# A change to a kernel

A Trainium2 kernel in raw Bass. Each change is traced through the code before it is run; then its result is given, and at the end why.

## The inputs

From the reference program:

~~~python
D_MODEL = 1024
BATCH = 1
SEQ = 512
DEPTH = 1
HG_HEADS = 8
HG_DK = 128
HG_DV = 128
HG_CHUNK = 64
RET_HEADS = 4
RET_DK = 256
RET_DV = 512
RET_CHUNK = 128
ROPE_BASE = 10000.0
PEER_HEADS = 8
PEER_NKEYS = 128
PEER_N_EXPERTS = PEER_NKEYS * PEER_NKEYS
PEER_QDIM = 256
PEER_HALF = PEER_QDIM // 2
PEER_TOPK = 16
PEER_BLOCK = 128
NORM_EPS = 1e-6
IN_SIZES = (HG_HEADS * HG_DK, HG_HEADS * HG_DK, HG_HEADS * HG_DV, HG_HEADS * HG_DV,
            RET_HEADS * RET_DK, RET_HEADS * RET_DK, RET_HEADS * RET_DV, RET_HEADS * RET_DV,
            D_MODEL, D_MODEL)
IN_WIDTH = (2 * HG_HEADS * HG_DK + 2 * HG_HEADS * HG_DV + 2 * RET_HEADS * RET_DK
            + 2 * RET_HEADS * RET_DV + 2 * D_MODEL)
CHUNK = 64
Q_BLOCK = 128
MIX = D_MODEL
W_LRU = MIX // 2
LRU_BLOCKS = 8
LRU_BW = W_LRU // LRU_BLOCKS
LRU_C = 8.0
CONV_A = 4
SB_HEADS = 4
SB_DH = MIX // 4 // SB_HEADS
SB_W = SB_HEADS * SB_DH
DF_HEADS = 4
DF_DV = MIX // 4 // DF_HEADS
DF_DQK = DF_DV // 2
CONV_FF = 3
def setup_inputs(seed=0):
    out = dict(first_inputs(seed))
    for name, value in second_inputs(seed + 1).items():
        if name != "x":
            out[name + "_2"] = value
    return out
def setup_inputs(seed=0):
    import zlib
    import numpy as np
    out = dict(_drawn_inputs(seed))
    spreads = {}
    factors = {'hg_norm_w': 3.133,
     'norm1_g_2': 3.236,
     'conv_a_b_2': 8.264,
     'b_rgate_2': 35.489,
     'b_igate_2': 33.208,
     'lam_k1_2': 8.0,
     'subln_g_2': 28.252,
     'norm2_g_2': 11.278,
     'conv_ff_b_2': 23.251,
     'final_g_2': 22.973}
    for name, (base, spread) in spreads.items():
        noise = np.random.default_rng([zlib.crc32(name.encode()), seed]).standard_normal(out[name].shape)
        drawn = base * np.exp(spread * noise) if base else spread * noise
        out[name] = __import__('jax').numpy.asarray(drawn.astype(out[name].dtype))
    for name, factor in factors.items():
        out[name] = (out[name] * factor).astype(out[name].dtype)
    return out
~~~

## The kernel

This version passes the check below. Parts that the changes do not touch are left out, as marked.

~~~python
import numpy as np
import concourse.bass as bass
from concourse import mybir
F32 = mybir.dt.float32
F32R = mybir.dt.float32r
U32 = mybir.dt.uint32
ACT = mybir.ActivationFunctionType
ALU = mybir.AluOpType
AX = mybir.AxisListType
P = 128
D = 1024
T = 512
KT = D // P
TT = T // P
DB = TT - 1
DT = DB * P
EPS = 1e-6
HG_HEADS, HG_DK = 8, 128
RET_HEADS, RET_DK, RET_DV = 4, 256, 512
PEER_HEADS, TOPK, NKEYS = 8, 16, 128
CHOICES = PEER_HEADS * TOPK
# ... lines 22 to 36 stand in the diff
CHUNKS = CHOICES // CHUNK
HELD_ROWS = 4
LRU_TILES = 4
SB_HEADS, SB_DH = 4, 64
DF_HEADS, DF_DV, DF_DQK = 4, 64, 32
FF = 2816
FF_TILES = FF // P
PLAIN_BANK = (0, 1, 5, 6, 0, 1)
UP_RING = (0, 1, 5, 6)
LAM_INIT = 0.8 - 0.6 * float(np.exp(-0.3 * 0))
LEVELS = [0, 64, 32, 16, 8, 4, 2, 1]
VEC = {}
_at = 0
for _name, _n in (("norm_mix", 8), ("bounds", 16), ("hg_norm", 8), ("norm_ffn", 8), ("final", 8),
                  ("norm1", 8), ("conv_a_w", 16), ("conv_a_b", 4), ("b_r", 4), ("b_i", 4), ("lam", 4),
                  ("subln", 1), ("norm2", 8), ("conv_ff_w", 3 * 2 * FF_TILES), ("conv_ff_b", 2 * FF_TILES),
                  ("final2", 8), ("lam_qk", 128)):
    VEC[_name] = (_at, _n)
    _at += _n
N_VEC = _at
TAB = {}
_at = 0
for _name, _n in (("identity", 128), ("later", 128), ("earlier", 128), ("halves", 128), ("iota16", 16), ("iota128", 128),
                  ("cos", 512), ("sin", 512), ("decay", RET_HEADS * 512), ("scan_keep", 512), ("distance", 512), ("levels", 8 * 128)):
# ... lines 61 to 67 left out
RAW = 4
FIRST_SUMS = 5
def sums_of_unit(u):
    n = UNITS - 1 - FIRST_SUMS
    return range(max(u - FIRST_SUMS, 0) * CHOICES // n, min(max(u + 1 - FIRST_SUMS, 0) * CHOICES // n, CHOICES))
# ... lines 73 to 78 left out
    def due(self, sem, n=1, back=0):
        self.base[sem.name] = self.base.get(sem.name, 0) + n
        value = least = self.base[sem.name] - back
        for reg, deltas, first in self.loops:
            step = deltas.get(sem.name, 0)
            if step:
                value = value + reg * step
                least += step * first
        assert least >= 0 or isinstance(value, int), sem.name
        return max(value, 0) if isinstance(value, int) else value
    def once(self, body, *args):
        before = dict(self.base)
# ... lines 91 to 105 left out
def build(nc, x, weights, vectors, tables, keys, lru_gates, out):
    top = nc.sbuf_base + (-nc.sbuf_base) % 64
    limit = nc.sbuf_usable_end
    def place(name, shape, at, dtype=F32):
        size = int(np.prod(shape[1:])) * 4
        assert top + at + size <= limit, (name, top + at + size, limit)
        return nc.alloc_sbuf_tensor_at(name, shape, dtype, offset=top + at)
    KB = 1024
# ... lines 114 to 120 left out
    SMALL = 80 * KB
# ... lines 122 to 132 left out
    A0 = TAB0 + 4 * TAB["cos"][0]
# ... lines 134 to 161 left out
    rvh = place("ret_head_v", [P, TT, RET_DV], X0)
    decay = place("decay", [P, RET_HEADS, T], X0 + 8 * KB)
    oh_hi = place("o_hg_hi", [P, 8, T], A0, F32R)
    oh_lo = place("o_hg_lo", [P, 8, T], X0, F32R)
    ga = place("gate_a", [P, 8, T], A0 + 16 * KB)
    gb = place("gate_b", [P, 8, T], A0 + 32 * KB)
    or_hi = place("o_ret_hi", [P, TT, RET_HEADS, T], A0 + 48 * KB, F32R)
    or_lo = place("o_ret_lo", [P, 16, T], W0, F32R)
    m_hi = place("merged_hi", [P, 8, T], A0 + 16 * KB, F32R)
    m_lo = place("merged_lo", [P, 8, T], A0 + 32 * KB, F32R)
    act_out_s = place("act_out_stage", [P, 2, T], A0)
    scores = place("scores", [P, TT, 16, NKEYS], A0 + 24 * KB)
    sub_keys = place("sub_keys", [P, 16, NKEYS], A0 + 56 * KB)
    peer_q = place("peer_q", [P, 16, T], A0 + 64 * KB)
    cand = place("cand", [P, PEER_HEADS, CANDS], SMALL + 2 * KB)
    place_f = place("place_f", [P, 4, CHOICES], SMALL + 6 * KB)
    low_f = place("low_f", [P, CHOICES], SMALL + 8 * KB)
    pick = place("pick", [P, CHOICES, TOPK], SMALL + 2 * KB)
    S1 = A0 + 96 * KB
    top_s = place("top_s", [P, 16, TOPK], S1)
    top_u = place("top_u", [P, 16, TOPK], S1 + KB, U32)
    best_s = place("best_s", [P, PEER_HEADS, TOPK], S1 + 3 * KB)
    best_u = place("best_u", [P, CHOICES], S1 + 3 * KB + 512, U32)
# ... lines 185 to 191 stand in the diff
    g_in = place("gates_in", [P, 2 * AHEAD, DT], A0 + 24 * KB)
    expert_w = place("expert_w", [P, KEY_SLOTS, DT], A0 + 36 * KB)
    v_raw = place("v_raw", [P, RAW, 1024], 32 * KB)
    ew_hi = place("ew_hi", [P, KEY_SLOTS, T], A0 + 64 * KB, F32R)
    ew_lo = place("ew_lo", [P, KEY_SLOTS, T], A0 + 72 * KB, F32R)
    v_hi = place("v_hi", [P, 2, 1024], A0 + 4 * KB, F32R)
    v_lo = place("v_lo", [P, 2, 1024], A0 + 12 * KB, F32R)
    summed = place("token_sums", [P, 1024], A0 + 20 * KB)
    late_slots = [place(f"v_rows{4 + n}", [P, 1024], at * KB) for n, at in enumerate((48, 52, 56, 60))]
    row_slot = [place(f"v_rows{n}", [P, 1024], A0 + at * KB) for n, at in enumerate((44, 48, 52, 56))] + late_slots
    row_w = place("row_weights", [P, CHOICES], S1 + 3 * KB)
    v_row = place("v_row_of_choice", [P, CHOICES], S1 + 2 * KB, U32)
    act_row = place("act_of_choice", [P, CHOICES], S1 + 4 * KB, U32)
    row_act = place("row_acts", [P, CHOICES], S1 + 4 * KB + 512)
    in2 = place("in2", [P, 16, T], A0)
    val2 = place("val2", [P, TT, 512], A0 + 32 * KB)
    mix_hi = place("mix_hi", [P, 8, T], A0 + 40 * KB, F32R)
    mix_lo = place("mix_lo", [P, 8, T], A0 + 56 * KB, F32R)
    B0 = A0 + 72 * KB
    lru_w = place("lru_w", [P, 8, P], B0)
    lru_y = [place(f"lru_y{n}", [P, T], B0 + (4 + 2 * n) * KB) for n in range(LRU_TILES)]
    lru_r, lru_t, lru_a, lru_root_s = ([place(f"lru_{name}{n}", [P, T], B0 + (at + 2 * n) * KB) for n in range(2)]
                                       for name, at in (("r", 12), ("t", 26), ("a", 30), ("root", 34)))
# ... lines 215 to 242 left out
    gates = nc.dram_tensor("gates", (NKEYS, NKEYS, DT), F32, kind="Internal").ap()
# ... lines 244 to 250 left out
    rows_ready, row_summed, v_hi_ready = (sem(n) for n in ("rows_ready", "row_summed", "v_hi_ready"))
# ... lines 252 to 259 left out
    gates_cleared, out_done = (sem(n) for n in ("gates_cleared", "out_done"))
    gates_added = [sem(f"gates_added{n}") for n in range(DB)]
# ... lines 262 to 281 left out
    dve_step, consts_set, h_ready, bounds_shifted, f_done = (sem(n) for n in (
        "dve_step", "consts_set", "h_ready", "bounds_shifted", "f_done"))
# ... lines 284 to 321 left out
    CONV_BANK = (7, 6, 0, 1)
# ... lines 323 to 344 left out
    def _(sp):
# ... lines 346 to 351 left out
            def four(i):
                for s in range(RAW):
                    load(i * RAW + (first + s), s)
            c.repeat(n // RAW, four)
        def opening(i):
            for s in range(RAW):
                sp.dma_start(resid[:, 2 * s:2 * s + 2, :], x[:, 2 * s:2 * s + 2, :]).then_inc(x_part[s], 16)
                load(i * RAW + s, s)
        copies = iter([(g, half, pair) for g in range(NKEYS // GROUP) for half in range(2) for pair in range(GROUP // 2)])
        def copy_values():
            g, half, pair = next(copies)
            tile = weights[START["experts"] + g * (2 * GROUP) + GROUP + half * (GROUP // 2) + pair, :, :]
            key = g * GROUP + 2 * pair
            sp.dma_start(values[key:key + 2, :, half, :].rearrange("e p n -> p e n"),
                         tile.rearrange("p (e n) -> p e n", e=2)).then_inc(values_copied, 16)
        c.once(opening, 0)
        sp.dma_start(tab[:], tables[:, 0:TAB["cos"][0]]).then_inc(tab_in, 16)
        sp.dma_start(masks[:].rearrange("p l n -> p (l n)"), tables[:, TAB["levels"][0]:TAB["levels"][0] + len(LEVELS) * P]).then_inc(masks_keys_lru_in, 16)
        sp.dma_start(scan_keep[:], tables[:, TAB["scan_keep"][0]:TAB["scan_keep"][0] + T]).then_inc(masks_keys_lru_in, 16)
        early = [*range(RAW, START["w_hg"])]
        for name, n in (("rg", 16), ("w_hg", 8), ("w_ret", 16), ("w_out", 8), ("peer_q", 16)):
            early += range(START[name], START[name] + n)
        for n, tile in enumerate(early):
# ... lines 375 to 384 stand in the diff
        def first_layer(g):
            def four(i):
                for s in range(RAW):
                    load(g * (2 * GROUP) + (i * RAW + (START["experts"] + s)), s)
            c.repeat(GROUP // RAW, four)
        c.repeat(NKEYS // GROUP, first_layer)
        def load_unit(g, i, u, first):
            sp.wait_ge(weighted, c.due(weighted, 2, back=2 * AHEAD))
            for e in range(2):
                key, slot = i * (2 * AHEAD) + (g * GROUP + 2 * u + e), 2 * u + e
                sp.dma_start(act_in[:, slot, :], acts[bass.ds(key, 1), :, 0:DT].rearrange("a p n -> (a p) n")).then_inc(key_in[u], 16)
                sp.dma_start(g_in[:, slot, :], gates[bass.ds(key, 1), :, :].rearrange("a k t -> (a k) t")).then_inc(key_in[u], 16)
            if first and u >= AHEAD // 2:
                sp.wait_ge(tile_done, VALUES)
            sp.wait_ge(split_done, c.due(split_done, 2, back=RAW if first and u < AHEAD // 2 else 2 * AHEAD))
            for half in range(2):
                tile = i * AHEAD + (START["experts"] + g * (2 * GROUP) + GROUP + half * (GROUP // 2) + u)
                sp.dma_start(raw_slot(2 * u + half), weights[bass.ds(tile, 1), :, :].rearrange("a p n -> (a p) n")).then_inc(raw_loaded[u], 16)
        for n in range(DB):
            sp.wait_ge(gates_added[n], 16 * CHOICES)
        for g in range(NKEYS // GROUP):
            for p in range(2):
                sp.wait_ge(act_spilled[p], c.due(act_spilled[p], 16 * GROUP // 2))
# ... lines 408 to 427 left out
        sp.wait_ge(final_done, 4)
        store(2, 4)
        sp.wait_ge(last_by_pool, KT // 2 + 3)
        store(7, 8)
        sp.wait_ge(final_done, 5)
        store(4, 5)
        sp.wait_ge(out_done, 16 * 5)
    @block.gpsimd
    def _(pool):
        c = Count(pool, pool_passed)
        one_col = ones[:, 0:1]
        pool.wait_ge(consts_set, 2)
        def split(slot, held=2):
            pair = slot % 2
            pool.wait_ge(raw_loaded[slot], c.due(raw_loaded[slot], 16))
            pool.wait_ge(tile_done, c.due(tile_done, 1, back=held))
            nc.gpsimd.tensor_tensor(w_hi[:, pair, :], w_raw[:, slot, :], one_col.to_broadcast((P, 1024)), ALU.mult).then_inc(hi_split, 1)
            pool.wait_ge(hi_split, c.due(hi_split))
            nc.gpsimd.tensor_tensor(w_lo[:, pair, :], w_raw[:, slot, :], f32(w_hi[:, pair, :]), ALU.subtract).then_inc(split_done, 1)
            pool.wait_ge(split_done, c.due(split_done))
        def four(i):
            for s in range(RAW):
                split(s)
# ... lines 451 to 459 stand in the diff
                    in_=gate_of[:, n, j:j + 1], in_offset=None).then_inc(gates_added[n], 16)
        pool.wait_ge(gates_cleared, 16 * CLEARS)
        for n in range(DB):
            add_gates(n)
        value_rows = values.rearrange("e p half n -> (e p) (half n)")
        act_words = acts.rearrange("e p (t one) -> (e p t) one", one=1)
        def fetch_rows(j):
            if j >= ROW_SLOTS:
                pool.wait_ge(row_summed, j - j % 2 - ROW_SLOTS + 2)
            pool.indirect_dma_start(
                out=row_slot[j % ROW_SLOTS][:], out_offset=None, in_=value_rows,
# ... lines 471 to 482 stand in the diff
        for p in range(2):
            pool.wait_ge(act_spilled[p], 16 * NKEYS // 2)
        fetch_acts(0)
        for j in range(HELD_ROWS, CHUNK):
            fetch_rows(j)
        for n in range(1, CHUNKS):
            fetch_acts(n)
            for j in range(n * CHUNK, n * CHUNK + CHUNK):
                fetch_rows(j)
        for s in range(RAW):
            c.due(raw_loaded[s], 16 * 2 * NKEYS // RAW)
        c.due(tile_done, 2 * NKEYS)
        tile = START["experts"] + 2 * NKEYS
        pool.wait_ge(split_done, c.due(split_done, 2 * NKEYS))
        c.repeat((START["out_2"] - tile) // RAW, four)
        def held_split(p):
            slot = 2 + p
            hi, lo = w_held[p]
            pool.wait_ge(raw_loaded[slot], c.due(raw_loaded[slot], 16))
            c.due(tile_done)
            if p == 0:
                pool.wait_ge(sb_z_done, TT * SB_HEADS)
                pool.wait_ge(df_p_ready, TT * 3 + 2)
# ... lines 506 to 525 left out
        for j in range(0, KT, 2):
            pool.wait_ge(last_by_act, j + 2)
            nc.gpsimd.tensor_tensor(last_sq[:, j, :], last_sq[:, j, :], last_sq[:, j + 1, :], ALU.add).then_inc(last_by_pool, 1)
# ... lines 529 to 533 left out
    def _(pe):
# ... lines 535 to 642 left out
        pe.wait_ge(consts_set, 2)
# ... lines 644 to 650 left out
        def tile_part(p, acc, part):
            if part == 0:
                pe.wait_ge(acc_read_act, c.due(acc_read_act, 1, back=2))
                pe.wait_ge(split_done, c.due(split_done))
            for k in (2 * part, 2 * part + 1):
                col = slice(k * P, (k + 1) * P)
                ins = three(acc, w_hi[:, p, col], w_lo[:, p, col], h_hi[:, k, :], h_lo[:, k, :], k == 0, k == KT - 1)
            if part == 3:
# ... lines 659 to 767 left out
                    if k == KT - 1:
                        pe.wait_ge(merged, c.due(merged, 0))
                    col = slice(k * P, (k + 1) * P)
                    ins = three(bank[0][:], w_hi[:, 0, col], w_lo[:, 0, col], m_hi[:, k, :], m_lo[:, k, :], k == 0, k == KT - 1)
                ins.then_inc(tile_done, 1)
        pe.wait_ge(acc_read_dve, c.due(acc_read_dve, 0, back=1))
        fresh_fm(16, 4, 0, acc_read_act)
        settle()
        pe.wait_ge(masks_keys_lru_in, 48)
        for tt in range(TT):
            pe.wait_ge(score_read, c.due(score_read, 4, back=8))
            for n in range(16):
                ins = mm(score_bank(tt, n // 4)[:, n % 4 * P:n % 4 * P + P], peer_q[:, n, tt * P:tt * P + P], sub_keys[:, n, :],
                         start=n % 4 == 0, stop=n % 4 == 3)
            ins.then_inc(score_done, 1)
        pe.wait_ge(score_read, c.due(score_read, 0, back=4))
        def first_layer(i):
            for n in range(RAW):
                hi, lo = value_slot(n)
                pe.wait_ge(acc_read_act, c.due(acc_read_act, 1, back=2))
                pe.wait_ge(split_done, c.due(split_done))
                for k in range(KT):
                    col = slice(k * P, (k + 1) * P)
                    ins = three(bank[n % 2][:], hi[:, col], lo[:, col], h_hi[:, k, :], h_lo[:, k, :], k == 0, k == KT - 1)
# ... lines 792 to 798 stand in the diff
        def second_layer(first, last):
            for q in range(2):
                for half in range(2):
                    pe.wait_ge(split_done, c.due(split_done))
                    hi, lo = value_slot(q * 2 + half)
                    ends = last and q == 1
                    for e in range(2):
                        if half == 0:
                            pe.wait_ge(ew_ready, c.due(ew_ready))
                        for m in range(4):
                            if first and q == half == e == 0 and m == 1:
                                pe.wait_ge(acc_read_act, c.due(acc_read_act, 0))
                            col = slice(e * 512 + m * P, e * 512 + m * P + P)
                            ins = three(bank[half * 4 + m][:, 0:DT], hi[:, col], lo[:, col],
                                        ew_hi[:, q * 2 + e, 0:DT], ew_lo[:, q * 2 + e, 0:DT],
                                        first and q == 0 and e == 0, ends and e == 1)
                            if ends and half == e == 1:
                                ins = turn_sums(4 + m)
                                if m < 3:
                                    ins.then_inc(bank_summed, 1)
                    if ends and half == 0:
                        pe.wait_ge(row_summed, CHOICES)
                        for m in range(4):
# ... lines 822 to 919 left out
        def late_part(n, parts):
            acc = bank[4 if n == 1 else 5]
            for part in parts:
                if part == 0:
# ... lines 924 to 928 left out
                for k in (2 * part, 2 * part + 1):
# ... lines 930 to 932 left out
                if part == 3:
                    ins.then_inc(tile_done, 1)
        def filler(h, first, end):
            for part in range(first, end):
                late_part(3 + 3 * h + part // 4, (part % 4,))
# ... lines 938 to 1086 left out
        pe.wait_ge(acc_read_dve, c.due(acc_read_dve, 0, back=1))
# ... lines 1088 to 1101 left out
        pe.wait_ge(ff_ready, c.due(ff_ready, 0, back=1))
        pe.wait_ge(acc_read_act, c.due(acc_read_act, 0))
        pe.wait_ge(acc_read_dve, c.due(acc_read_dve, 0, back=2))
# ... lines 1105 to 1126 left out
    def _(act):
# ... lines 1128 to 1171 left out
        act.wait_ge(consts_set, 1)
# ... lines 1173 to 1197 left out
        def far_decays(i, e):
# ... lines 1199 to 1203 left out
            for n, (j, bias) in enumerate(((1, None), (2, total[1]), (3, skip[:]), (2, None), (3, total[2]), (3, None))):
                extra = {} if bias is None else {"bias": bias}
# ... lines 1206 to 1243 left out
        for tt in range(TT):
# ... lines 1245 to 1343 left out
        for tt in range(TT):
# ... lines 1345 to 1358 left out
        for key in range(NKEYS - 2):
# ... lines 1360 to 1362 left out
            if key % CHOICE_TILES == SHARES_AT and key // CHOICE_TILES < TT:
# ... lines 1364 to 1369 left out
        def key_hi(key):
            act.wait_ge(weighted, key + 1)
            fn(ew_hi[:, key % KEY_SLOTS, 0:DT], expert_w[:, key % KEY_SLOTS, :], ACT.Copy).then_inc(ew_hi_ready, 1)
# ... lines 1373 to 1415 left out
        act.wait_ge(plain_read, c.due(plain_read, 6, back=2))
# ... lines 1417 to 1591 left out
    def _(dve):
        c = Count(dve, dve_passed)
        ve = nc.vector
# ... lines 1595 to 1597 left out
        def pair(hi, lo, value, done):
            ve.tensor_copy(hi, value).then_inc(dve_step, 1)
            dve.wait_ge(dve_step, c.due(dve_step))
            tt_(lo, value, f32(hi), ALU.subtract).then_inc(done, 1)
            dve.wait_ge(done, c.due(done))
        def square_added(k, slot=0, at=2):
            dve.wait_ge(sq_staged, c.due(sq_staged))
            if k:
                tt_(sq[:, slot, :], sq[:, slot, :], bank[at + k % 2][:], ALU.add).then_inc(sq_added, 1)
# ... lines 1607 to 1618 left out
                tt_(where(u), bank[PLAIN_BANK[u]][:], rstd[:], ALU.mult).then_inc(plain_read, 1)
            def scale(k):
                stt(bank[2 + k % 3][:], resid[:, k, :], gain(k), bank[7][:], ALU.mult, ALU.mult).then_inc(norm_scaled, 1)
            for u in range(plain - 2):
                evict(u)
            if between:
                between()
            dve.wait_ge(rstd_spread, c.due(rstd_spread))
            for k in range(3):
                scale(k)
            evict(plain - 2)
            dve.wait_ge(h_ready, c.due(h_ready, KT))
            for k in range(KT):
                dve.wait_ge(norm_hi, c.due(norm_hi))
                tt_(h_lo[:, k, :], bank[2 + k % 3][:], f32(h_hi[:, k, :]), ALU.subtract).then_inc(h_ready, 1)
                dve.wait_ge(h_ready, c.due(h_ready))
                if k + 3 < KT:
                    scale(k + 3)
                if k == 3:
                    evict(plain - 1)
            dve.wait_ge(norm_scaled, c.due(norm_scaled, KT))
            dve.wait_ge(plain_read, c.due(plain_read, plain))
        ve.memset(eps[:], EPS).then_inc(consts_set, 1)
# ... lines 1642 to 1647 stand in the diff
        dve.wait_ge(dve_step, c.due(dve_step))
        tt_(tiny[:, 0:8], b0, tiny[:, 16:24], ALU.subtract).then_inc(dve_step, 1)
        dve.wait_ge(dve_step, c.due(dve_step))
        tt_(tiny[:, 8:16], b1, tiny[:, 16:24], ALU.subtract).then_inc(bounds_shifted, 1)
        dve.wait_ge(bounds_shifted, c.due(bounds_shifted))
        for k in range(KT):
            plain_low(k, v("norm_mix", k))
            square_added(k)
        tt_(gains[:, 8:16], v("final", 0, 8), v("final", 0, 8), ALU.mult).then_inc(dve_step, 1)
        dve.wait_ge(dve_step, c.due(dve_step))
        ts(gains[:, 8:16], gains[:, 8:16], EPS, None, ALU.add).then_inc(gains_ready, 1)
        ve.memset(gains[:, 16:17], EPS * EPS).then_inc(gains_ready, 1)
        tt_(gains[:, 0:8], v("final", 0, 8), v("norm1", 0, 8), ALU.mult).then_inc(dve_step, 1)
        dve.wait_ge(dve_step, c.due(dve_step))
        normed_parts(lambda k: v("norm_mix", k), 4, lambda u: hk[:, u, :])
        dve.wait_ge(tab_in, c.due(tab_in, 16))
        dve.wait_ge(bounds_exp, c.due(bounds_exp))
        tt_(tiny[:, 16:24], tiny[:, 0:8], tiny[:, 8:16], ALU.add).then_inc(dve_step, 1)
        dve.wait_ge(dve_step, c.due(dve_step))
        ve.reciprocal(tiny[:, 16:24], tiny[:, 16:24]).then_inc(dve_step, 1)
        dve.wait_ge(dve_step, c.due(dve_step))
        tt_(tiny[:, 24:32], tiny[:, 0:8], tiny[:, 16:24], ALU.mult).then_inc(dve_step, 1)
        dve.wait_ge(dve_step, c.due(dve_step))
        ts(tiny[:, 32:40], tiny[:, 24:32], -1.0, 1.0, ALU.mult, ALU.add).then_inc(dve_step, 1)
        dve.wait_ge(dve_step, c.due(dve_step))
        dve.wait_ge(acc_read_act, c.due(acc_read_act, 8))
        for h in range(HG_HEADS):
            ts(hb[:, h, :], hk[:, h, :], tiny[:, 32 + h:33 + h], tiny[:, 24 + h:25 + h], ALU.mult, ALU.add).then_inc(dve_step, 1)
            dve.wait_ge(dve_step, c.due(dve_step))
        ts(hk[:], hb[:], -1.0, 1.0, ALU.mult, ALU.add).then_inc(f_done, 1)
# ... lines 1678 to 1680 left out
        def scan(h):
            ve.tensor_tensor_scan(one(hb, h), scan_keep[:], one(hb, h), 0.0, ALU.mult, ALU.add).then_inc(decay_done, 1)
# ... lines 1683 to 1721 left out
        def far_start(i, e):
            tiles = one(hb, i).rearrange("p (j n) -> p j n", n=P)
            tt_(e, tiles[:, 0:3, P - 1:P].to_broadcast((P, 3, P)), tiles[:, 0:3, :], ALU.subtract).then_inc(far_e_ready, 1)
            tt_(skip[:], tiles[:, 1, P - 1:P], tiles[:, 2, P - 1:P], ALU.add).then_inc(far_e_ready, 1)
# ... lines 1726 to 1763 left out
        def turned_by_position(i):
            dve.wait_ge(ret_s_done, c.due(ret_s_done, 0))
            cos, sin = cos_sin[:, 0, :], cos_sin[:, 1, :]
            for n, (src, dst) in enumerate(((rq, rot_q), (rk, rot_k))):
                x1, x2 = one(src, i * 2), one(src, i * 2 + 1)
                for m, (f1, f2, op) in enumerate(((cos, sin, ALU.subtract), (sin, cos, ALU.add))):
# ... lines 1770 to 1772 left out
                    done = rot_ready if n == m == 1 else dve_step
                    tt_(dst[:, m, :], rtmp[:, 0, :], rtmp[:, 1, :], op).then_inc(done, 1)
                    dve.wait_ge(done, c.due(done))
        def ret_head(i, last=False):
# ... lines 1777 to 1788 left out
            for m in range(4):
                o = rv[:, m, bass.ds(i * RET_DV, T)]
                done = normed if m == 3 else dve_step
                tt_(o, o, bank[6][:], ALU.mult).then_inc(done, 1)
# ... lines 1793 to 1800 left out
                gain = vec[:, bass.ds(n + VEC["hg_norm"][0], 1)]
                stt(one(hq_, n), one(hq_, n), gain, tmp[:, p, :], ALU.mult, ALU.mult).then_inc(normed, 1)
                dve.wait_ge(normed, c.due(normed))
        c.once(hg_norm, 0)
        dve.wait_ge(cos_distance_in, 32)
        turned_by_position(0)
        c.loop(1, HG_HEADS // 2, hg_norm)
        c.once(ret_head, 0)
        c.loop(1, RET_HEADS - 1, ret_head)
        c.once(ret_head, RET_HEADS - 1, True)
        def gate(p, o, hi, lo):
            dve.wait_ge(silu_done, c.due(silu_done))
            c.alone()
            tt_(bank[p][:], o, bank[p][:], ALU.mult).then_inc(gate_product, 1)
            dve.wait_ge(gate_hi, c.due(gate_hi))
            c.alone()
            tt_(lo, bank[p][:], f32(hi), ALU.subtract).then_inc(gated, 1)
            dve.wait_ge(gated, c.due(gated))
        def hg_gate(i):
            for p in range(2):
                n = i * 2 + p
                gate(p, one(hq_, n), one(oh_hi, n), one(oh_lo, n))
        def ret_gate(h):
# ... lines 1824 to 1829 stand in the diff
            for p in range(2):
                dve.wait_ge(tile_done, c.due(tile_done))
                g = one(ga, i * 2 + p)
                tt_(g, g, bank[p][:], ALU.mult).then_inc(acc_read_dve, 1)
                dve.wait_ge(acc_read_dve, c.due(acc_read_dve))
        c.repeat(4, branch_hg)
        c.base[tile_done.name] = START["w_ret"]
        def merge(i):
            for p in range(2):
                n = i * 2 + p
                dve.wait_ge(tile_done, c.due(tile_done, 2))
                tt_(bank[p][:], one(gb, n), bank[p][:], ALU.mult).then_inc(dve_step, 1)
                dve.wait_ge(dve_step, c.due(dve_step))
                tt_(bank[p][:], one(ga, n), bank[p][:], ALU.add).then_inc(merge_summed, 1)
                dve.wait_ge(merge_hi, c.due(merge_hi))
                c.alone()
# ... lines 1846 to 1852 stand in the diff
            dve.wait_ge(acc_read_dve, c.due(acc_read_dve))
        for k in range(KT):
            if k % 2 == 0:
                dve.wait_ge(x_part[k // 2], 32)
            to_residual(k, bank[k % 2])
            plain_low(k, v("norm_ffn", k))
            square_added(k)
        normed_parts(lambda k: v("norm_ffn", k), 4, lambda u: peer_q[:, u, :])
        lam, u, z, z2, s = v("lam", 0, 4), tiny[:, 0:4], tiny[:, 4:8], tiny[:, 8:12], tiny[:, 12:16]
        ts(z, lam, -1.0, None, ALU.mult).then_inc(dve_step, 1)
        dve.wait_ge(dve_step, c.due(dve_step))
        tt_(z, z, lam, ALU.min).then_inc(lam_by_dve, 1)
        dve.wait_ge(lam_by_dve, c.due(lam_by_dve))
        dve.wait_ge(lam_by_act, c.due(lam_by_act))
        ts(z2, u, 2.0, None, ALU.add).then_inc(dve_step, 1)
        dve.wait_ge(dve_step, c.due(dve_step))
        ve.reciprocal(z2, z2).then_inc(dve_step, 1)
        dve.wait_ge(dve_step, c.due(dve_step))
        tt_(z, u, z2, ALU.mult).then_inc(dve_step, 1)
        dve.wait_ge(dve_step, c.due(dve_step))
        tt_(z2, z, z, ALU.mult).then_inc(dve_step, 1)
        dve.wait_ge(dve_step, c.due(dve_step))
        ts(s, z2, 1.0 / 17, 1.0 / 15, ALU.mult, ALU.add).then_inc(dve_step, 1)
        dve.wait_ge(dve_step, c.due(dve_step))
        for odd in (13, 11, 9, 7, 5, 3, 1):
            tt_(s, s, z2, ALU.mult).then_inc(dve_step, 1)
            dve.wait_ge(dve_step, c.due(dve_step))
            ts(s, s, 1.0 / odd, None, ALU.add).then_inc(dve_step, 1)
# ... lines 1881 to 1885 left out
        stt(s, s, 2.0, u, ALU.mult, ALU.add).then_inc(dve_step, 1)
# ... lines 1887 to 1892 left out
        ve.tensor_reduce(tiny[:, 56:58], tmp[:, 0, 0:64].rearrange("p (a n) -> p a n", n=32), AX.X, ALU.add).then_inc(dve_step, 1)
# ... lines 1894 to 1913 left out
        def keys_by_half(tt):
            return bank[6 + tt % 2][:, 0:16 * TOPK].rearrange("p (h two r) -> p two h r", two=2, r=TOPK)
        def places_of(tt):
            return bank[6 + tt % 2][:, 16 * TOPK:16 * TOPK + 2 * CHOICES].rearrange("p (a n) -> p a n", n=CHOICES)
        def choose_halves(tt, first, end):
# ... lines 1919 to 1925 left out
            ve.tensor_copy(bank[6 + tt % 2][:, 0:16 * TOPK].rearrange("p (n r) -> p n r", r=TOPK), top_u[:]).then_inc(dve_step, 1)
            by_half = top_s[:].rearrange("p (h two) r -> p two h r", two=2)
            n = FULL_ROWS * TOPK
            for first, rows, width, part in ((0, FULL_ROWS, TOPK, cand[:, :, 0:n]), (FULL_ROWS, TOPK - FULL_ROWS, SHORT, cand[:, :, n:CANDS])):
                shape = (P, PEER_HEADS, rows, width)
                tt_(part.rearrange("p h (a b) -> p h a b", b=width), by_half[:, 0, :, first:first + rows].unsqueeze(3).to_broadcast(shape),
                    by_half[:, 1, :, 0:width].unsqueeze(2).to_broadcast(shape), ALU.add).then_inc(dve_step, 1)
            dve.wait_ge(dve_step, c.due(dve_step, 3))
        def choose(first=0, end=PEER_HEADS):
            best16([(cand[:, h, :], best_s[:, h, :], best_u[:, h * TOPK:h * TOPK + TOPK]) for h in range(first, end)])
# ... lines 1936 to 1938 left out
            for n, (op, amount) in enumerate(((ALU.logical_shift_right, 4), (ALU.bitwise_and, TOPK - 1),
# ... lines 1940 to 1942 left out
            tt_(best_s[:], best_s[:], denom[:, 0, :].unsqueeze(2).to_broadcast((P, PEER_HEADS, TOPK)), ALU.subtract).then_inc(best_shifted, 1)
        def places(tt):
# ... lines 1945 to 1948 left out
            ts(place_f[:, 2, :], place_f[:, 2, :], -(FULL_ROWS * TOPK // SHORT - FULL_ROWS), None, ALU.add).then_inc(dve_step, 1)
# ... lines 1950 to 1952 left out
            tt_(place_f[:, 2:4, :], place_f[:, 2:4, :], low_f[:].unsqueeze(1).to_broadcast((P, 2, CHOICES)), ALU.mult).then_inc(dve_step, 1)
            dve.wait_ge(dve_step, c.due(dve_step))
            tt_(places_of(tt), place_f[:, 0:2, :], place_f[:, 2:4, :], ALU.add).then_inc(dve_step, 1)
            dve.wait_ge(dve_step, c.due(dve_step))
        def pick_keys(tt, n):
            p3 = pick[:]
            p4 = pick[:].rearrange("p (h k) r -> p h k r", k=TOPK)
            tt_(p3, places_of(tt)[:, n, :].unsqueeze(2).to_broadcast((P, CHOICES, TOPK)),
                t_("iota16").unsqueeze(1).to_broadcast((P, CHOICES, TOPK)), ALU.is_equal).then_inc(dve_step, 1)
            dve.wait_ge(dve_step, c.due(dve_step))
            tt_(p4, p4, keys_by_half(tt)[:, n].unsqueeze(2).to_broadcast((P, PEER_HEADS, TOPK, TOPK)), ALU.mult).then_inc(dve_step, 1)
            dve.wait_ge(dve_step, c.due(dve_step))
        def picked(n):
            ve.tensor_reduce(chosen[:, n, :], pick[:], AX.X, ALU.add).then_inc(dve_step, 1)
            dve.wait_ge(dve_step, c.due(dve_step))
        def chosen_gates(tt):
            dve.wait_ge(best_exp, c.due(best_exp))
            ve.tensor_reduce(denom[:, 0, :], best_s[:], AX.X, ALU.add).then_inc(dve_step, 1)
# ... lines 1971 to 1973 left out
            tt_(chosen[:, 3, :].rearrange("p (h k) -> p h k", k=TOPK), best_s[:],
                denom[:, 1, :].unsqueeze(2).to_broadcast((P, PEER_HEADS, TOPK)), ALU.mult).then_inc(dve_step, 1)
            dve.wait_ge(dve_step, c.due(dve_step))
        def count_tokens():
            tt_(pick[:, :, 0], t_("identity"), t_("iota128"), ALU.mult).then_inc(dve_step, 1)
            dve.wait_ge(dve_step, c.due(dve_step))
            ve.tensor_reduce(tiny[:, 62:63], pick[:, :, 0], AX.X, ALU.add).then_inc(dve_step, 1)
            dve.wait_ge(dve_step, c.due(dve_step))
        def place_rows(tt):
            ts(tiny[:, 44:45], tiny[:, 62:63], float(tt * P), None, ALU.add).then_inc(dve_step, 1)
            stt(low_f[:], chosen[:, 0, :], float(NKEYS), chosen[:, 1, :], ALU.mult, ALU.add).then_inc(dve_step, 1)
            dve.wait_ge(dve_step, c.due(dve_step, 2))
            if tt == DB:
                ve.tensor_copy(v_row[:], low_f[:]).then_inc(dve_step, 1)
            else:
                ve.tensor_copy(chosen[:, 2, :], low_f[:]).then_inc(dve_step, 1)
            dve.wait_ge(dve_step, c.due(dve_step))
            ts(low_f[:], low_f[:], float(DT if tt < DB else T), tiny[:, 44:45], ALU.mult, ALU.add).then_inc(dve_step, 1)
            dve.wait_ge(dve_step, c.due(dve_step))
            if tt == DB:
                ve.tensor_copy(act_row[:], low_f[:]).then_inc(rows_ready, 1)
            else:
                ve.tensor_copy(gate_at[:, tt, :], low_f[:]).then_inc(dve_step, 1)
                dve.wait_ge(dve_step, c.due(dve_step))
# ... lines 1998 to 2014 stand in the diff
            tt_(lo, w_raw[:, n % RAW, :], f32(hi), ALU.subtract).then_inc(split_done, 1)
        def choices(tt, part):
            if part in (0, 1, 3, 4):
                choose_halves(tt, *{0: (0, 5), 1: (5, 9), 3: (9, 14), 4: (14, 16)}[part])
            elif part == 5:
                choose(0, PEER_HEADS // 2)
            elif part == 6:
                choose(PEER_HEADS // 2)
            elif part == 8:
                places(tt)
            elif part == 9:
                pick_keys(tt, 0)
            elif part == 10:
                picked(0)
                pick_keys(tt, 1)
            elif part == 12:
                picked(1)
                chosen_gates(tt)
            elif part == 13:
                place_rows(tt)
            elif part > 13 and tt < DB:
                merge_equal(tt, part - 14)
        count_tokens()
# ... lines 2038 to 2047 stand in the diff
                dve.wait_ge(ew_ready, key - KEY_SLOTS + 1)
            dve.wait_ge(key_in[u % AHEAD], 64 * (u // AHEAD + 1))
            tt_(expert_w[:, key % KEY_SLOTS, :], act_in[:, s, :], g_in[:, s, :], ALU.mult).then_inc(weighted, 1)
        def key_lo(key):
            s = key % KEY_SLOTS
            dve.wait_ge(weighted, key + 1)
            dve.wait_ge(ew_hi_ready, key + 1)
            tt_(ew_lo[:, s, 0:DT], expert_w[:, s, :], f32(ew_hi[:, s, 0:DT]), ALU.subtract).then_inc(ew_ready, 1)
        def value_lo(n):
            hi, lo = value_slot(n)
            dve.wait_ge(v_hi_ready, NKEYS + n + 1)
            tt_(lo, raw_slot(n), f32(hi), ALU.subtract).then_inc(split_done, 1)
        def add_row(j):
            chunk, rows = j // CHUNK, row_slot[j % ROW_SLOTS]
            if j % CHUNK == 0:
# ... lines 2063 to 2069 stand in the diff
            else:
                dve.wait_ge(row_summed, j)
                stt(summed[:], rows[:], row_w[:, j:j + 1], summed[:], ALU.mult, ALU.add).then_inc(row_summed, 1)
        def unit(u):
            sums = sums_of_unit(u)
            value_lo(2 * u)
            if len(sums) > 0:
                add_row(sums[0])
            key_lo(2 * u)
            key_lo(2 * u + 1)
            value_lo(2 * u + 1)
            if len(sums) > 2:
                add_row(sums[1])
            for key in range(2 * u + 2, min(2 * u + 4, NKEYS)):
                weigh_key(key)
            if len(sums) > 1:
                add_row(sums[-1])
        for key in range(2):
            weigh_key(key)
        for key in range(2):
            key_lo(key)
        for key in range(2, 4):
            weigh_key(key)
        value_lo(0)
# ... lines 2094 to 2096 left out
        def sweep_added(k):
            tt_(bank[k][:], resid[:, k, :], bank[k][:], ALU.add).then_inc(x_added, 1)
# ... lines 2099 to 2119 left out
        def lru_conv(n):
            xa, y, part = in2[:, n, :], lru_y[n], bank[CONV_BANK[n]]
            dve.wait_ge(conv_begun, c.due(conv_begun))
            for back in (3, 2):
                stt(part[:, back:T], xa[:, 0:T - back], v("conv_a_w", (3 - back) * 4 + n), part[:, back:T], ALU.mult, ALU.add).then_inc(dve_step, 1)
                dve.wait_ge(dve_step, c.due(dve_step))
            stt(y[:, 1:T], xa[:, 0:T - 1], v("conv_a_w", 8 + n), part[:, 1:T], ALU.mult, ALU.add).then_inc(conv_done, 1)
            ve.tensor_copy(y[:, 0:1], part[:, 0:1]).then_inc(conv_done, 1)
# ... lines 2128 to 2133 left out
        def lru_states(pair):
# ... lines 2135 to 2139 left out
            for n in both:
                var = recurrence_bank(n)[0]
                dve.wait_ge(lru_decays, 6 * pair + 5 + n % 2)
                stt(var[:], var[:], 1.0, lru_t[n % 2][:], ALU.add, ALU.mult).then_inc(lru_var, 1)
            dve.wait_ge(dve_step, c.due(dve_step, 2))
            for n in both:
# ... lines 2146 to 2149 left out
                ve.tensor_tensor_scan(lru_h[:, n, :], lru_a[n % 2][:], u[:], 0.0, ALU.mult, ALU.add).then_inc(lru_scanned, 1)
# ... lines 2151 to 2164 left out
        ts(tiny[:, 60:61], tiny[:, 60:61], LAM_INIT, -1.0, ALU.add, ALU.mult).then_inc(dve_step, 1)
# ... lines 2166 to 2172 left out
        def sb_softplus(h):
# ... lines 2174 to 2177 left out
            for j in range(TT):
                N = T - j * P
                dve.wait_ge(sb_ln, TT * h + j + 1)
                stt(sbw[h][:, j, 0:N], z[:, j, 0:N], 0.0, sbt[:, j, 0:N], ALU.max, ALU.add).then_inc(dve_step, 1)
# ... lines 2182 to 2188 left out
        def earlier_only(h, done):
            tt_(sbw[h][:, :, 0:P], sbw[h][:, :, 0:P], t_("earlier").unsqueeze(1).to_broadcast((P, TT, P)), ALU.mult).then_inc(done, 1)
# ... lines 2191 to 2205 left out
        def df_logits(h, i):
# ... lines 2207 to 2214 left out
            ve.tensor_reduce(df_stat[:, 0:2], dfs[:, :, 0:N], AX.X, ALU.min).then_inc(df_max, 1)
        def df_maps(h, i):
# ... lines 2217 to 2226 left out
            stt(dfp[:, 0:N], e[:, 1, 0:N], stat[10], dfp[:, 0:N], ALU.mult, ALU.add).then_inc(df_p_ready, 1)
# ... lines 2228 to 2308 left out
        def ff_pair(i, first):
            for p in range(2):
# ... lines 2311 to 2314 left out
                stt(y[:, 1:T], bank[UP_RING[first + p]][:, 0:T - 1], w[1], y[:, 1:T], ALU.mult, ALU.add).then_inc(dve_step, 1)
                dve.wait_ge(dve_step, c.due(dve_step))
                stt(y[:, 2:T], bank[UP_RING[first + p]][:, 0:T - 2], w[0], y[:, 2:T], ALU.mult, ALU.add).then_inc(acc_read_dve, 1)
# ... lines 2318 to 2332 left out
        dve.wait_ge(tile_done, c.due(tile_done, FF_TILES, back=1))
        for n in range(KT):
# ... lines 2335 to 2338 left out
            tt_(resid[:, n, :], resid[:, n, :], bank[n][:], ALU.add).then_inc(down_read, 1)
# ... lines 2340 to 2346 left out
def tables_of_shapes():
    f = np.float32
    tab = np.zeros((P, N_TAB), f)
# ... lines 2350 to 2369 left out
    masks = np.zeros((P, len(LEVELS), P), f)
# ... lines 2371 to 2377 left out
def kernel(**inputs):
# ... lines 2379 to 2400 left out
    up = fm(a["w_ff_up_2"][0]).reshape(2, FF_TILES, P, 1024).transpose(1, 0, 2, 3).reshape(-1, P, 1024)
# ... lines 2402 to 2418 left out
        np.broadcast_to(lam_qk, (P, 128))], axis=1)
    gates_2 = np.zeros((P, 8, P), np.float32)
# ... lines 2421 to 2440 left out
~~~

## The check

Each version is built for the chip and then run in the instruction-level simulator with its race detector on. The run must end, and the outputs must be finite and agree with the reference within bounds. A version can fail by a data race, a semaphore race, a deadlock, NaN or inf, wrong values, a read of memory that it has not written, or a refusal by the build. The simulator fills memory that was never written with NaN and refuses most reads of bytes that still belong to an earlier tile.

## Change 1, to the kernel above

~~~diff
--- before.py
+++ after.py
@@ -22,15 +22,16 @@
 FULL_ROWS, SHORT = 4, 4
 CANDS = FULL_ROWS * TOPK + (TOPK - FULL_ROWS) * SHORT
 GROUP = 32
-CHOICE_TILES = 22
-MERGE_PARTS = 8
+CHOICE_TILES = 30
+MERGE_PARTS = 16
 SHARES_AT = 7
-HEAD_CHOICES = TOPK
+PART = CHOICES // MERGE_PARTS
 KEY_SLOTS = 4
 UNITS = NKEYS // 2
 AHEAD = 4
 COPY_FROM = 8
-CLEARS = 8
+CLEARS = 64
+CLEAR_FROM = 10
 PAIR_SLOTS = 4
 ROW_SLOTS = 2 * PAIR_SLOTS
 CHUNK = 8
@@ -185,7 +186,7 @@
     place_u = place("place_u", [P, 4, CHOICES], S1, U32)
     chosen = place("chosen", [P, 4, CHOICES], S1 + 5 * KB)
     denom = place("denom", [P, 2, PEER_HEADS], S1 + 7 * KB)
-    zeros = place("zeros", [P, DT], S1 + 12 * KB)
+    zeros = place("zeros", [P, DT], A0 + 110 * KB)
     gate_at = place("gate_row_of_choice", [P, DB, CHOICES], S1 + 8 * KB, U32)
     gate_of = place("gate_of_choice", [P, DB, CHOICES], S1 + 10 * KB)
     act_in = place("acts_in", [P, 2 * AHEAD, DT], A0 + 80 * KB)
@@ -375,10 +376,10 @@
             load(tile, n % RAW)
             if COPY_FROM <= n < COPY_FROM + NKEYS:
                 copy_values()
-            clear = n - (len(early) - CLEARS)
+            clear = n - CLEAR_FROM
             if clear == 0:
                 sp.wait_ge(consts_set, 3)
-            if clear >= 0:
+            if 0 <= clear < CLEARS:
                 some = NKEYS // CLEARS
                 sp.dma_start(gates[clear * some:clear * some + some, :, :].rearrange("e k t -> k e t"),
                              zeros[:].unsqueeze(1).to_broadcast((P, some, DT))).then_inc(gates_cleared, 16)
@@ -451,9 +452,10 @@
         c.repeat(START["experts"] // RAW, four)
         gate_words = gates.rearrange("e k (t one) -> (e k t) one", one=1)
         def add_gates(n):
-            pool.wait_ge(rows_ready, n + 1)
             for j in range(CHOICES):
-                if j and j % HEAD_CHOICES == 0:
+                if j % PART == 0:
+                    pool.wait_ge(rows_ready, n * MERGE_PARTS + j // PART + 1)
+                if j and j % TOPK == 0:
                     pool.wait_ge(gates_added[n], 16 * j)
                 pool.indirect_dma_start(
                     out=gate_words, out_offset=bass.IndirectOffsetOnAxis(ap=gate_at[:, n, j:j + 1], axis=0),
@@ -471,12 +473,12 @@
                 in_offset=bass.IndirectOffsetOnAxis(ap=v_row[:, j:j + 1], axis=0)).then_inc(v_row_in[j // 2 % PAIR_SLOTS], 16)
         def fetch_acts(n):
             if n > 1:
-                pool.wait_ge(rows_ready, TT + (n - 1))
+                pool.wait_ge(rows_ready, DB * MERGE_PARTS + 1 + (n - 1))
             for j in range(n * CHUNK, n * CHUNK + CHUNK):
                 pool.indirect_dma_start(
                     out=row_act[:, j:j + 1], out_offset=None, in_=act_words,
                     in_offset=bass.IndirectOffsetOnAxis(ap=act_row[:, j:j + 1], axis=0)).then_inc(row_act_in[n % 2], 16)
-        pool.wait_ge(rows_ready, TT)
+        pool.wait_ge(rows_ready, DB * MERGE_PARTS + 1)
         pool.wait_ge(values_copied, 16 * NKEYS)
         for j in range(HELD_ROWS):
             fetch_rows(j)
@@ -792,7 +794,7 @@
                 ins.then_inc(tile_done, 1)
         c.repeat(NKEYS // RAW, first_layer)
         pe.wait_ge(score_read, c.due(score_read, 0))
-        pe.wait_ge(rows_ready, TT)
+        pe.wait_ge(rows_ready, DB * MERGE_PARTS + 1)
         pe.wait_ge(acc_read_act, c.due(acc_read_act, 0, back=1))
         def turn_sums(k):
             return nc.tensor.transpose(bank[k][:, DT:T], summed[:, k * P:k * P + P], t_("identity"))
@@ -1642,6 +1644,7 @@
         dve.wait_ge(consts_set, 1)
         ve.memset(ones[:], 1.0).then_inc(consts_set, 1)
         dve.wait_ge(consts_set, 2)
+        ve.memset(zeros[:], 0.0).then_inc(consts_set, 1)
         dve.wait_ge(consts_in, c.due(consts_in, 16))
         b0, b1 = v("bounds", 0, 8), v("bounds", 8, 8)
         tt_(tiny[:, 16:24], b0, b1, ALU.max).then_inc(dve_step, 1)
@@ -1824,6 +1827,7 @@
             for m in range(4):
                 gate(m % 2, rv[:, m, bass.ds(h * RET_DV, T)], or_hi[:, m, bass.ds(h, 1), :].rearrange("p a n -> p (a n)"), one(or_lo, h * 4 + m))
         c.repeat(4, hg_gate)
+        dve.wait_ge(gates_cleared, 16 * CLEARS)
         c.repeat(RET_HEADS, ret_gate)
         c.base[tile_done.name] = START["w_hg"] + 16
         def branch_hg(i):
@@ -1846,7 +1850,6 @@
                 tt_(one(m_lo, n), bank[p][:], f32(one(m_hi, n)), ALU.subtract).then_inc(merged, 1)
                 dve.wait_ge(merged, c.due(merged))
         c.repeat(4, merge)
-        ve.memset(zeros[:], 0.0).then_inc(consts_set, 1)
         def to_residual(k, acc):
             dve.wait_ge(tile_done, c.due(tile_done))
             tt_(resid[:, k, :], resid[:, k, :], acc[:], ALU.add).then_inc(acc_read_dve, 1)
@@ -1998,17 +2001,13 @@
         def merge_equal(tt, part):
             n = CHOICES // MERGE_PARTS
             big, own = (P, n, CHOICES), slice(part * n, part * n + n)
-            pairs = pick[:].rearrange("p a b -> p (a b)").rearrange("p (j k) -> p j k", k=CHOICES)
+            pairs = pick[:, 0:n * CHOICES // TOPK, :].rearrange("p a b -> p (a b)").rearrange("p (j k) -> p j k", k=CHOICES)
             tt_(pairs, chosen[:, 2, own].unsqueeze(2).to_broadcast(big), chosen[:, 2, :].unsqueeze(1).to_broadcast(big), ALU.is_equal).then_inc(dve_step, 1)
             dve.wait_ge(dve_step, c.due(dve_step))
             tt_(pairs, pairs, chosen[:, 3, :].unsqueeze(1).to_broadcast(big), ALU.mult).then_inc(dve_step, 1)
             dve.wait_ge(dve_step, c.due(dve_step))
-            done = rows_ready if part == MERGE_PARTS - 1 else dve_step
-            ve.tensor_reduce(gate_of[:, tt, own], pairs, AX.X, ALU.add).then_inc(done, 1)
-            if done is rows_ready:
-                dve.wait_ge(rows_ready, tt + 1)
-            else:
-                dve.wait_ge(done, c.due(done))
+            ve.tensor_reduce(gate_of[:, tt, own], pairs, AX.X, ALU.add).then_inc(rows_ready, 1)
+            dve.wait_ge(rows_ready, tt * MERGE_PARTS + part + 1)
         def tile_lo(n):
             hi, lo = value_slot(n)
             dve.wait_ge(v_hi_ready, n + 1)
@@ -2038,10 +2037,12 @@
         dve.wait_ge(split_done, START["experts"])
         for n in range(2):
             tile_lo(n)
+        for part in range(2):
+            choices(0, part)
         for n in range(2, NKEYS):
             tile_lo(n)
-            if n - 2 < TT * CHOICE_TILES:
-                choices((n - 2) // CHOICE_TILES, (n - 2) % CHOICE_TILES)
+            if n < TT * CHOICE_TILES:
+                choices(n // CHOICE_TILES, n % CHOICE_TILES)
         def weigh_key(key):
             s, u = key % (2 * AHEAD), key // 2
             if key >= KEY_SLOTS:
@@ -2063,7 +2064,7 @@
                 col = slice(j, j + CHUNK)
                 dve.wait_ge(row_act_in[chunk % 2], 16 * CHUNK * (chunk // 2 + 1))
                 tt_(row_w[:, col], row_act[:, col], chosen[:, 3, col], ALU.mult).then_inc(rows_ready, 1)
-                dve.wait_ge(rows_ready, TT + (chunk + 1))
+                dve.wait_ge(rows_ready, DB * MERGE_PARTS + 1 + (chunk + 1))
             dve.wait_ge(v_row_in[j // 2 % PAIR_SLOTS], 32 * (j // ROW_SLOTS + 1))
             if j == 0:
                 ts(summed[:], rows[:], row_w[:, 0:1], None, ALU.mult).then_inc(row_summed, 1)
~~~

### Trace

1. The hunks in order.
- Constants: `CHOICE_TILES` 22 to 30, `MERGE_PARTS` 8 to 16, new `PART` = 128/16 = 8, `HEAD_CHOICES` gone, `CLEARS` 8 to 64, new `CLEAR_FROM = 10`.
- `zeros` moves from S1+12 KB (A0+108 KB) to A0+110 KB.
- SP: the `gates` clears go out at n = 10..73 instead of with the last eight early tiles.
- Pool: `add_gates` waits `rows_ready` per part; `fetch_acts` and the wait before `fetch_rows` use a new base.
- PE: its wait on `rows_ready` becomes `DB * MERGE_PARTS + 1`.
- DVE: the `zeros` memset moves to the start; a wait on `gates_cleared` stands before `ret_gate`; `merge_equal` increments `rows_ready` in every part and uses half of `pick`; `choices` starts one tile earlier; `add_row` uses the new base.

2. `consts_set`: eps gives 1, ones gives 2, and zeros now gives 3 right after `dve.wait_ge(consts_set, 2)`. The printed waits of the other engines are act 1, pool 2, pe 2 and SP 3. Could a wait for 2 be met by the third increment? No: the third is issued only once 2 is reached. The memset is fp32 in SBUF, and nothing precedes it except two constants, so SP's wait for 3 at n = 10 cannot be held up by later work.

3. Clears: `some` = 128/64 = 2. First trip clear=0 covers keys 0:2, a middle one clear=32 covers 64:66, the last clear=63 covers 126:128. All 128 keys are cleared once. The source is `[P, 2, 384]` by broadcast and the destination `k e t`, so the shapes agree. Does `early` hold 74 entries? The printed families alone give 16+8+16+8+16 = 64, and `COPY_FROM <= n < COPY_FROM + NKEYS` already needs 136 entries for all copies. Pool waits 16*64 = 1024, the full sum, before its first scatter; no partial count is used.

4. Who else uses A0+110..111.5 KB while the clears read it? `act_in` ends at A0+92 KB, `gate_of` at S1+11.5 = A0+107.5 KB, and `lru_root` at B0+38 = A0+110 KB exactly. `or_hi` ends at A0+80 KB, `gb` at A0+48 KB. `or_lo` is 32 KB from W0, whose place is left out, as are lines 134 to 161. `or_lo` is written by DVE in `ret_gate`, and the new `dve.wait_ge(gates_cleared, 16 * CLEARS)` stands before that. So if `or_lo` covers `zeros`, the reads have landed first. Early buffers in the omitted lines cannot be checked. The end grows by 2 KB over the old `zeros`, and the total cannot be formed from the printed lines.

5. Can that new DVE wait deadlock? The last clear follows `load` at n = 73, tile `early[73]` = 77. The w_in columns make 12288/128 = 96 tiles; 16 of them appear as "rg", leaving 80 before it, in line with `START["w_hg"] + 16` for the tile count afterwards. Loading tile 77 needs the split of about tile 73, and that needs `tile_done` of about 72. Pool does these splits (`c.repeat(START["experts"] // RAW, four)`), not DVE. The first 80 tiles precede the ret gates, and DVE has completed `hg_gate` by then, so PE is not waiting on `ret_gate` to pass tile 77. Besides these loads, SP's clears depend only on `consts_set` 3. No cycle shows; omitted waits of the loader are not guessed at.

6. `rows_ready`: `merge_equal` part 0 of tt 0 gives 1, part 15 gives 16; tt 1 gives 17..32; tt 2 gives 33..48. `place_rows(3)` gives 49 with `act_row`. `DB * MERGE_PARTS + 1` = 49. Pool at n=0, j=0 waits 1; n=1, j=64 waits 16+8+1 = 25, the merge of part 8, columns 64..71; n=2, j=120 waits 48. Each part writes `own` = part*8..part*8+8, exactly the next eight columns read. `gate_at[:, tt, :]` is complete and waited for before part 0. DVE writes other columns of `gate_of` meanwhile, so the bytes are disjoint.

7. The row weights: chunk 0 increments to 50 and waits 49+1 = 50; chunk 15 waits 65. `fetch_acts(2)` waits 50, chunk 0 done with the `row_act_in[0]` parity and its columns. `fetch_acts(15)` waits 63, reached after chunk 13. That is the same lag as the old TT base. Any `rows_ready` wait in ACT's omitted lines is unseen.

8. Repeated addresses: within one scatter each of the 128 partitions is a different token, so the indices are unique. Equal experts of one token across heads carry the merged total, and `if j and j % TOPK == 0: pool.wait_ge(gates_added[n], 16 * j)` keeps heads apart: j=16 waits 256, the full increments of 16 DMAs. The Trainium skill says only the full increment orders DMAs, and these are full. Within a head the top-16 choices differ. The granularity is unchanged at 16.

9. `merge_equal` shape: n = 8, `pick[:, 0:64, :]` is 1024 words, regrouped as [8, 128]. `big` = (P, 8, 128), and the reduce gives 8 columns. Bytes SMALL+2..6 KB overlap `cand` (ends 5.5 KB), dead by then. The reduce's wait `rows_ready >= tt * 16 + part + 1` holds the next part's write of `pairs`. `dve_step` now counts two per part, both through `c.due`, so nothing drifts.

10. `choices` schedule: parts 0 and 1 run after `tile_lo(1)`, then n = 2 gives (0,2), n = 29 gives (0,29), n = 30 gives (1,0), n = 119 gives (3,29). Parts 14..29 are 16 merge parts. All four tiles finish below 128. For tt = 3 parts above 13 do nothing.

11. ACT handshake: ACT serves `best_shifted` at key 30*tt+7. DVE issues it at part 6, n = 30*tt+6, needing only `v_hi_ready` n+1 = 7 for tt 0; formerly n = 8 needed 9. At part 12 DVE waits `best_exp` having already supplied the low parts through tile 12, so ACT can reach key 7. For tt = 3 the key is 97, inside range(126). No deadlock.

12. Does starting part 0 one tile sooner read `scores` early, or write bank 6 early at part 4? `tile_lo(0)` and `tile_lo(1)` already require ACT's first value highs. The wait for scores itself would be in lines 1919 to 1925, left out. PE's first layer uses banks 0 and 1 (`bank[n % 2]`), so DVE's banks 6 and 7 do not meet it. `fetch_rows` into A0+44..60 KB over `scores` and `sub_keys` waits for 49, after the last choose. That closes on `pool.wait_ge(rows_ready, DB * MERGE_PARTS + 1)`.

13. Nothing printed fails. The riskiest new access is the early, long-lived read of `zeros` at A0+110 KB; the printed overlap risk is closed by `dve.wait_ge(gates_cleared, 16 * CLEARS)` before `ret_gate`. What remains is an unseen early buffer at those bytes, then the space limit, then an unseen score wait. The forecast is a pass.

Verdict before the run: it passes the check (chance of passing: 82 in 100).

### Result

The version passed the check. It also gave the right result on a Trainium2 chip.

## Why change 1 passed

A near version failed with a data race:

~~~text
RaceCondition: Single-core race (core 0)
WRITE(gates) without proper synchronization with prior op WRITE(gates) that updates gates_added0 to 176, but this WRITE only waited on gates_added0 >= 0. Both are SDMA packets (numbered per (queue, engine) ring, over the whole run, in the order their producers registered them): prior is packet #10 on SWDGE queue 0 (qPoolDynamic) engine 9; current is packet #20 on SWDGE queue 0 (qPoolDynamic) engine 9: same ring (engine 9), but no packet from #10 up to (not including) #20 carries DMB or WB, and a bit on the later packet itself orders nothing before it. Remedy: DMB or WB on the earlier packet (o [cut]
[cut]
~~~

From that version to this one:

~~~diff
--- before.py
+++ after.py
@@ -33,5 +33,4 @@
 CLEARS = 64
 CLEAR_FROM = 10
-IN_FLIGHT = 24
 PAIR_SLOTS = 4
 ROW_SLOTS = 2 * PAIR_SLOTS
@@ -457,6 +456,6 @@
                 if j % PART == 0:
                     pool.wait_ge(rows_ready, n * MERGE_PARTS + j // PART + 1)
-                    if j >= IN_FLIGHT:
-                        pool.wait_ge(gates_added[n], 16 * (j - IN_FLIGHT + PART))
+                if j and j % TOPK == 0:
+                    pool.wait_ge(gates_added[n], 16 * j)
                 pool.indirect_dma_start(
                     out=gate_words, out_offset=bass.IndirectOffsetOnAxis(ap=gate_at[:, n, j:j + 1], axis=0),
@@ -2039,8 +2038,10 @@
         for n in range(2):
             tile_lo(n)
+        for part in range(2):
+            choices(0, part)
         for n in range(2, NKEYS):
             tile_lo(n)
-            if n - 2 < TT * CHOICE_TILES:
-                choices((n - 2) // CHOICE_TILES, (n - 2) % CHOICE_TILES)
+            if n < TT * CHOICE_TILES:
+                choices(n // CHOICE_TILES, n % CHOICE_TILES)
         def weigh_key(key):
             s, u = key % (2 * AHEAD), key // 2
~~~

The most fragile place is the scatter loop in `add_gates`. A token may pick the same expert in two heads. `merge_equal` gives both columns the merged total but leaves both addresses, so two DMAs can write one word of `gates`.

In this version `if j and j % TOPK == 0:` with `pool.wait_ge(gates_added[n], 16 * j)` waits out all of tile n's earlier scatters before each new head. At j = 16 it needs 256, the full count of the 16 DMAs issued. Inside a head the sixteen choices differ, and each partition is another token, so those writes need no order.

The near version dropped that wait and waited only from j = 24. The message's prior write brings `gates_added0` to 176 = 16 × 11, which is j = 10, head 0. The later write had waited for 0, so its j is below 24; likely j = 20, in head 1. Nothing ordered the two.

The deciding rule comes from the message (same ring, no barrier bits) and from the Trainium skill's DMA page: one queue does not order a DMA's write after an earlier DMA's write, and a wait for the earlier one's full completion count does.

The per-part `rows_ready` waits order gate production against the scatters, not scatter against scatter.

The trace in hindsight. The forecast was right. Step 8 decided it: it separates repeats across heads from distinct choices within a head and finds 256 at j = 16, the very wait the near version lacked. Step 13 ranks `zeros` as the riskiest access, while the near run points to the scatters of step 8. Steps 4, 5, 11 and 12 rested partly on left-out lines: the place of W0 and early buffers, the loader's waits, ACT's side of the handshake, and the wait for scores. The pass settles these for this build: space sufficed, no cycle formed, and neither the moved `zeros` nor the earlier `choices` raced.

To carry over. When waits around indirect scatters into one DRAM table are regrouped, find which scatters can name the same word, and check that a full-count wait on the earlier of them stands between them, as here at each new head; a wait on the producer of the data does not order the writes.
